# A change to a kernel

A Trainium2 kernel in Tile. Each change is traced through the code before it is run; then its result is given, and at the end why.

## The inputs

From the reference program:

~~~python
D_MODEL = 1024
BATCH = 1
SEQ = 1024
DEPTH = 1
CHUNK = 64
Q_BLOCK = 128
NORM_EPS = 1e-6
DA_HEADS = 4
DA_QK_DIM = 64
DA_V_DIM = 2 * DA_QK_DIM
DA_WIDTH = DA_HEADS * DA_V_DIM
ROPE_THETA = 500000.0
ROT_DIM = DA_QK_DIM // 4
ML_HEADS = 4
ML_DIM = 128
ML_WIDTH = ML_HEADS * ML_DIM
CONV_WIDTH = 4
MIX_WIDTH = DA_WIDTH + ML_WIDTH
D_FF = ((8 * D_MODEL // 3 + 255) // 256) * 256
DA_QK_COLS = DA_HEADS * 2 * DA_QK_DIM
IN_SIZES = (DA_QK_COLS, DA_QK_COLS, DA_WIDTH,
            ML_WIDTH, ML_WIDTH, ML_WIDTH, ML_WIDTH,
            ML_HEADS, ML_HEADS)
IN_WIDTH = sum(IN_SIZES)
kernel_name = "hybrid_diffattn_mlstm_block"
_drawn_inputs = setup_inputs
def setup_inputs(seed: int = 0) -> dict:
    key = jax.random.key(seed)
    ks = jax.random.split(key, 20)
    f32 = jnp.float32
    nrm = lambda k, shape, scale: jax.random.normal(k, shape, f32) * scale
    x = jax.random.normal(ks[0], (BATCH, SEQ, D_MODEL), f32)
    offset = jax.random.randint(ks[1], (BATCH, 1), 0, 64, dtype=jnp.int32) * CHUNK
    positions = offset + jnp.arange(SEQ, dtype=jnp.int32)[None, :]
    gate_b = jnp.stack([
        nrm(ks[2], (DEPTH, ML_HEADS), 0.1),
        jnp.broadcast_to(jnp.linspace(3.0, 6.0, ML_HEADS, dtype=f32), (DEPTH, ML_HEADS))
        + nrm(ks[3], (DEPTH, ML_HEADS), 0.01)], axis=1)
    return {
        "x": x,
        "positions": positions,
        "mix_norm_g": 1.0 + nrm(ks[4], (DEPTH, D_MODEL), 0.02),
        "w_in": nrm(ks[5], (DEPTH, D_MODEL, IN_WIDTH), D_MODEL ** -0.5),
        "da_lambda": nrm(ks[6], (DEPTH, 4, DA_QK_DIM), 0.1),
        "da_subln_g": 1.0 + nrm(ks[7], (DEPTH, DA_V_DIM), 0.02),
        "ml_conv_w": nrm(ks[8], (DEPTH, CONV_WIDTH, 2 * ML_WIDTH), CONV_WIDTH ** -0.5),
        "ml_conv_b": nrm(ks[9], (DEPTH, 2 * ML_WIDTH), 0.01),
        "ml_gate_b": gate_b,
        "ml_norm_g": 1.0 + nrm(ks[10], (DEPTH, ML_WIDTH), 0.02),
        "w_out": nrm(ks[11], (DEPTH, MIX_WIDTH, D_MODEL), MIX_WIDTH ** -0.5),
        "ffn_norm_g": 1.0 + nrm(ks[12], (DEPTH, D_MODEL), 0.02),
        "w_gate": nrm(ks[13], (DEPTH, D_MODEL, D_FF), D_MODEL ** -0.5),
        "w_up": nrm(ks[14], (DEPTH, D_MODEL, D_FF), D_MODEL ** -0.5),
        "w_down": nrm(ks[15], (DEPTH, D_FF, D_MODEL), D_FF ** -0.5),
        "final_norm_g": 1.0 + nrm(ks[16], (D_MODEL,), 0.02),
    }
def setup_inputs(seed=0):
    import zlib
    import numpy as np
    out = dict(_drawn_inputs(seed))
    spreads = {}
    factors = {'mix_norm_g': 2.697,
     'da_subln_g': 15.458,
     'ml_conv_b': 45.075,
     'ml_norm_g': 7.805,
     'ffn_norm_g': 4.541,
     'final_norm_g': 8.185}
    for name, (base, spread) in spreads.items():
        noise = np.random.default_rng([zlib.crc32(name.encode()), seed]).standard_normal(out[name].shape)
        drawn = base * np.exp(spread * noise) if base else spread * noise
        out[name] = __import__('jax').numpy.asarray(drawn.astype(out[name].dtype))
    for name, factor in factors.items():
        out[name] = (out[name] * factor).astype(out[name].dtype)
    return out
~~~

## The kernel

This version passes the check below. Parts that the changes do not touch are left out, as marked.

~~~python
from contextlib import ExitStack
import numpy as np
import concourse.bass as bass
import concourse.tile as tile
from concourse import mybir
from concourse.masks import make_identity
from concourse._compat import with_exitstack
F32 = mybir.dt.float32
F32R = mybir.dt.float32r
BF16 = mybir.dt.bfloat16
I32 = mybir.dt.int32
AF = mybir.ActivationFunctionType
ALU = mybir.AluOpType
AX = mybir.AxisListType
PSUM = bass.MemoryType.PSUM
DRAM = bass.MemoryType.DRAM
P = 128
S = 1024
NT = 8
KC = 8
FC = 22
EPS = 1e-6
NEG = -1e30
INV_FREQ = [float(v) for v in
            np.float32(500000.0) ** (-np.arange(0, 16, 2, dtype=np.float32) / np.float32(16))]
TWO_PI = (6.28125, 0.0019350051879882812, 3.019916050561733e-07)
MAGIC = 12582912.0
PI_CLAMP = 3.1415925
QK_DIM = 64 ** -0.5
ML_K = 0.5 * 128 ** -0.5
RING, RING_A, RING_F = 10, 5, 7
PB = 4
FILL = 0.36
TM0, TM1 = 6, 10
@with_exitstack
def block_kernel(ctx, tc, x, xT, pos, cols, gate_b, lam_in, w_vg, w_mo, w_m, w_qk, w_dv,
# ... lines 37 to 39 left out
    const = ctx.enter_context(tc.tile_pool(name="const", bufs=1))
    dram = ctx.enter_context(tc.tile_pool(name="dram", bufs=1, space=DRAM))
    qk_d = [[dram.tile([P, 512], F32, name=f"qk_d{p}_{t}") for t in range(NT)] for p in range(2)]
    mx_da = [dram.tile([P, 256], F32, name=f"mx_da{t}") for t in range(NT)]
    mx_db = [dram.tile([P, 256], F32, name=f"mx_db{t}") for t in range(NT)]
    mx_ml = dram.tile([P, NT, 512], F32, name="mx_ml")
    og_d = dram.tile([P, NT, 512], F32, name="og_d")
    g_d = [dram.tile([P, S], F32, name=f"g_d{f}") for f in range(FC)]
    x1_d = [dram.tile([P, S], F32, name=f"x1_d{t}") for t in range(NT)]
    h2_d = [dram.tile([P, 4, 512], F32, name=f"h2_d{a}") for a in range(2)]
    ident = const.tile([P, P], F32, name="ident")
    make_identity(nc, ident)
    colt = const.tile([P, 64], F32, name="colt")
# ... lines 53 to 56 left out
    mhalf = const.tile([P, NT], F32, name="mhalf")
    dve.memset(mhalf, -0.5)
    rstd = const.tile([P, NT], F32, name="rstd")
    rstdh = const.tile([P, NT], F32, name="rstdh")
    cosx = const.tile([P, NT, 8], F32, name="cosx")
    sinx = const.tile([P, NT, 8], F32, name="sinx")
    neglam = const.tile([P, 1], F32, name="neglam")
    def rsqrt_of(dst, src):
        pool.tensor_tensor(dst, src, mhalf[:, 0:src.shape[1]], op=ALU.pow)
    def split(hi, lo, src, eng=None):
        act.copy(hi, src)
        (eng or dve).tensor_sub(lo, src, hi.bitcast(F32))
    def split_scaled(hi, lo, src, scale):
        act.mul(hi, src, scale)
        dve.scalar_tensor_tensor(lo, src, scale, hi.bitcast(F32), op0=ALU.mult, op1=ALU.subtract)
    slots = ctx.enter_context(tc.tile_pool(name="slots", bufs=1, reuse_waits="tile"))
    ringa = ctx.enter_context(tc.tile_pool(name="ringa", bufs=RING_A, reuse_waits="tile"))
    ring_n = [0]
    def quads(name):
        return {(hl, kh, u): slots.tile([P, 4, 512], F32R, tag=f"{'AB'[u]}{hl}{kh}", name=f"{name}{hl}{kh}{u}")
                for u in range(2) for kh in range(2) for hl in range(2)}
    def ring_tile(ringb, n_all):
        i = ring_n[0] % n_all
        ring_n[0] += 1
        w = (ringa if i < RING_A else ringb).tile([P, 2, 512], F32R, tag="w", name="w")
        return w[:, 0], w[:, 1]
    def load_k(stage, ringb, src, n, k):
        st = stage.tile([P, n], F32, tag="wst", name="wst")
        sp.dma_start(st, src[:, k, :])
        h, l = (v[:, :n] for v in ring_tile(ringb, RING))
        split(h, l, st)
        return h, l
    def load_w(stage, ringb, src, n):
        return [load_k(stage, ringb, src, n, k) for k in range(KC)]
    def tok_k(ps, hT, t, w, k):
        ts = slice(t % 4 * P, (t % 4 + 1) * P)
        ah, al = (hT[hl, k // 4, t // 4][:, k % 4, ts] for hl in range(2))
        pe.matmul(ps, ah, w[k][0], start=(k == 0), stop=False)
        pe.matmul(ps, ah, w[k][1], start=False, stop=False)
        pe.matmul(ps, al, w[k][0], start=False, stop=(k == KC - 1))
    def token_major(ps, hT, t, w):
        for k in range(KC):
            tok_k(ps, hT, t, w, k)
            yield
    def chain(*gens):
        for g in gens:
            yield from g
    def drain(gen):
        for _ in gen:
            pass
    def mix(main, filler):
        due = 0.0
        for amount in main:
            due += amount
            while due >= 1.0:
                due -= 1.0
                if next(filler, 1) is not None:
                    due = 0.0
    U, L = slice(0, 64), slice(64, 128)
    def attention(pools, dv, finish, order, kbufs):
        big, work, psS, psT = pools
        kk_, qs, avs, lsums, pos_ = {}, {}, {}, {}, {}
        def prep(pr, i):
            if pr not in kk_:
                kk_[pr] = (big.tile([P, 2, S], F32R, name=f"k0_{pr}", tag="k0", bufs=kbufs),
                           big.tile([P, 2, S], F32R, name=f"k1_{pr}", tag="k1", bufs=kbufs))
            k0, k1 = kk_[pr]
            qk = work.tile([P, 512], F32, tag="qk", name="qk")
            sp.dma_start(qk, qk_d[pr][i])
            tp = psT.tile([P, 4, P], F32, tag="t", name="tqk")
            for j in range(4):
                pe.transpose(tp[:, j, :], qk[:, j * P:(j + 1) * P], ident)
            q0 = work.tile([P, 2, P], F32R, tag="q0", name="q0")
            q1 = work.tile([P, 2, P], F32R, tag="q1", name="q1")
            ql = work.tile([P, 2, P], F32R, tag="ql", name="ql")
            tq, tk = tp[:, 0:2, :], tp[:, 2:4, :]
            ts = slice(i * P, (i + 1) * P)
            act.copy(k0[U, :, ts], tk[U])
            act.copy(k1[L, :, ts], tk[L])
            act.copy(q0[U], tq[U])
            act.copy(q0[L], tq[U])
            act.copy(q1[U], tq[L])
            act.copy(q1[L], tq[L])
            dve.tensor_sub(k0[L, :, ts], tk[U], k0[U, :, ts].bitcast(F32))
            dve.tensor_sub(k1[U, :, ts], tk[L], k1[L, :, ts].bitcast(F32))
            dve.tensor_sub(ql[U], tq[U], q0[U].bitcast(F32))
            dve.tensor_sub(ql[L], tq[L], q1[L].bitcast(F32))
            qs[pr, i] = (q0, q1, ql)
            lsums[pr, i] = work.tile([P, 2, 2], F32, tag="lsum", name="lsum", bufs=4)
        def scores(pr, i, h):
# ... lines 147 to 153 left out
            for m in range(2):
                qm, km, hr = (q0, k0, U) if m == 0 else (q1, k1, L)
                s = psS.tile([P, 2, 512], F32, tag="s", name="s")
# ... lines 157 to 161 left out
                mx = work.tile([P, 1], F32, tag="mx", name="mx", bufs=4)
                sv = s[:, 0:nb, :n] if nb == 2 else s[:, 0, :n]
                dve.reduce_max(mx, sv, axis=AX.XY if nb == 2 else AX.X)
                nmx = work.tile([P, 1], F32, tag="nmx", name="nmx", bufs=4)
                dve.tensor_scalar_mul(nmx, mx, -QK_DIM)
                p = work.tile([P, S], F32, tag="p", name="p", bufs=PB)
# ... lines 168 to 170 left out
            rc = work.tile([P, 1], F32, tag="rc", name="rc", bufs=4)
            dve.reciprocal(rc, lsum[:, h, 1:2])
            c1 = work.tile([P, 1], F32, tag="c1", name="c1", bufs=4)
# ... lines 174 to 178 left out
        def transp(pr, i, h):
            av = avs.pop((pr, i, h))
            at = work.tile([P, NT, P], F32, tag="at", name="at", bufs=1)
            for j0 in range(0, i + 1, 4):
                j1 = min(j0 + 4, i + 1)
                tpa = psT.tile([P, 4, P], F32, tag="t", name="tat")
                for j in range(j0, j1):
                    pe.transpose(tpa[:, j - j0, :], av[:, j * P:(j + 1) * P], ident)
                act.copy(at[:, j0:j1, :], tpa[:, 0:j1 - j0, :])
            return at
        def values(pr, i, h, at):
            hh = 2 * pr + h
            po = psT.tile([P, 4, P], F32, tag="t", name="to")
            for j in range(i + 1):
                pe.matmul(po[:, 0, :], at[:, j, :], dv[:, j, hh * P:(hh + 1) * P],
                          start=(j == 0), stop=(j == i))
            ob = work.tile([P, P], F32, tag="ob", name="ob", bufs=4)
            dve.tensor_copy(ob, po[:, 0, :])
            pos_[pr, i, h] = ob
            if h == 0:
                return
            ssq = work.tile([P, 2], F32, tag="ssq", name="ssq")
            for h in range(2):
                junk = work.tile([P, P], BF16, tag="junk", name="junk")
                act.activation(junk, pos_[pr, i, h], AF.Square, accum_out=ssq[:, h:h + 1])
            l0 = lsums[pr, i][:, :, 0]
            l2 = work.tile([P, 2], F32, tag="l2", name="l2")
            dve.tensor_mul(l2, l0, l0)
            dve.tensor_scalar_mul(l2, l2, EPS)
            vv = work.tile([P, 2], F32, tag="vv", name="vv")
            dve.scalar_tensor_tensor(vv, ssq, 1.0 / P, l2, op0=ALU.mult, op1=ALU.add)
            ff = work.tile([P, 2], F32, tag="ff", name="ff")
            rsqrt_of(ff, vv)
            finish[pr](i, [pos_.pop((pr, i, h)) for h in range(2)], ff)
        prepped, last = set(), None
        def need(u):
            if u[:2] not in prepped:
                prepped.add(u[:2])
                with tc.high_priority():
                    prep(*u[:2])
        need(order[0])
        yield order[0], 0
        for x_, u in enumerate(order):
            with tc.high_priority():
                scores(*u)
            yield u, 0
            if x_ + 1 < len(order):
                need(order[x_ + 1])
            if last:
                with tc.high_priority():
                    at = transp(*last)
                yield u, 1
                with tc.high_priority():
                    values(*last, at)
            yield u, 2
            last = u
        with tc.high_priority():
            at = transp(*last)
        yield last, 1
        with tc.high_priority():
            values(*last, at)
    pman = ctx.enter_context(tc.manual_schedule(engines={pe.engine}))
    with ExitStack() as pa:
        hT = quads("hT")
        stage = pa.enter_context(tc.tile_pool(name="stage", bufs=3, reuse_waits="tile"))
        ring = pa.enter_context(tc.tile_pool(name="ringb", bufs=RING - RING_A, reuse_waits="tile"))
        def qk_tiles(pr, psd, work, w, tiles):
            for t in tiles:
                ps = psd.tile([P, 512], F32, tag="d", name="dqk")
                yield from token_major(ps, hT, t, w)
                qt = work.tile([P, 8, 64], F32, tag="qt", name="qt")
                act.mul(qt.rearrange("p a b -> p (a b)"), ps, rstd[:, t:t + 1])
                x1, x2 = qt[:, :, 0:8], qt[:, :, 8:16]
                cb_ = cosx[:, t].unsqueeze(1).broadcast_to([P, 8, 8])
                sb_ = sinx[:, t].unsqueeze(1).broadcast_to([P, 8, 8])
                r = [work.tile([P, 8, 8], F32, tag=f"r{u}", name=f"r{u}") for u in range(4)]
                dve.tensor_tensor(r[0], x1, cb_, op=ALU.mult)
                dve.tensor_tensor(r[1], x2, sb_, op=ALU.mult)
                dve.tensor_tensor(r[2], x2, cb_, op=ALU.mult)
                dve.tensor_tensor(r[3], x1, sb_, op=ALU.mult)
                dve.tensor_sub(x1, r[0], r[1])
                dve.tensor_add(x2, r[2], r[3])
                sp.dma_start(qk_d[pr][t], qt.rearrange("p a b -> p (a b)"))
        with ExitStack() as pm:
            big = pm.enter_context(tc.tile_pool(name="ml_big", bufs=1, side="right"))
            work = pm.enter_context(tc.tile_pool(name="ml_work", bufs=2, side="right"))
            psd = pm.enter_context(tc.tile_pool(name="psd", bufs=4, space=PSUM))
            psm = pm.enter_context(tc.tile_pool(name="psm", bufs=4, space=PSUM))
            ssq = big.tile([P, NT], F32, name="ssq")
            junk = big.tile([P, S], BF16, name="junk")
            po_, wo_ = [], []
            for t in range(NT):
                pool_, tg = (psd, "d") if t < 4 else (psm, "m")
                po_.append(pool_.tile([P, 512], F32, tag=tg, name=f"po{t}"))
            xtags = (("qkT0", 2), ("qkT1", 2), ("n2", 1), ("ogh", 1), ("qkT0", 2), ("qkT1", 2), ("acc", 1),
                     ("n2", 1))
            for k in range(KC):
                st = work.tile([P, S], F32, tag="z", name="xst")
# ... lines 277 to 286 left out
            for t in range(NT):
                xt = work.tile([P, S], F32, tag=xtags[t][0], name="xt", bufs=xtags[t][1])
# ... lines 289 to 296 left out
            for t in range(NT):
                og = work.tile([P, 512], F32, tag="qt", name="og")
                act.activation(og, po_[t], AF.Tanh, scale=rstdh[:, t:t + 1])
                sp.dma_start(og_d[:, t, :], og)
            V = big.tile([P, NT, 4, 129], F32, name="V")
            pool.memset(V[:, :, :, 128:129], 1.0)
            G = big.tile([P, 2, NT, 4], F32, name="G")
            gb = big.tile([P, 8], F32, name="gb")
            sp.dma_start(gb, gate_b.partition_broadcast(P))
            def vg_out(b, t, ps):
                act.mul(V[:, t, 2 * b:2 * b + 2, 0:P],
                        ps[:, 0:256].rearrange("p (h e) -> p h e", e=P), rstd[:, t:t + 1])
                dve.scalar_tensor_tensor(G[:, b, t, :], ps[:, 256:260], rstd[:, t:t + 1],
                                         gb[:, 4 * b:4 * b + 4], op0=ALU.mult, op1=ALU.add)
            for b_ in range(2):
                wv = load_w(stage, ring, w_vg[b_], 260)
                for t in range(NT):
                    ps = psd.tile([P, 512], F32, tag="d", name="dvg")
                    drain(token_major(ps[:, :260], hT, t, wv))
                    vg_out(b_, t, ps)
            pi = big.tile([P, NT], I32, name="pi")
            sp.dma_start(pi, pos)
            pf = big.tile([P, NT], F32, name="pf")
            dve.tensor_copy(pf, pi)
            ang = big.tile([P, NT, 8], F32, name="ang")
            for j in range(8):
                dve.tensor_scalar_mul(ang[:, :, j], pf, INV_FREQ[j])
            kk = big.tile([P, NT, 8], F32, name="kk")
# ... lines 325 to 333 left out
            lv = big.tile([P, 2, 2, 64], F32, name="lv")
            sp.dma_start(lv, lam_in.partition_broadcast(P))
            lp = big.tile([P, 2, 64], F32, name="lp")
            dve.tensor_mul(lp, lv[:, :, 0, :], lv[:, :, 1, :])
            ls = big.tile([P, 2], F32, name="ls")
            dve.reduce_sum(ls, lp, axis=AX.X)
            le = big.tile([P, 2], F32, name="le")
# ... lines 341 to 345 left out
            ones = big.tile([P, P], F32, name="ones")
            pool.memset(ones, 1.0)
            maskb = big.tile([P, 4, P], BF16, name="maskb")
# ... lines 349 to 351 left out
            identb = big.tile([P, P], BF16, name="identb")
            dve.tensor_copy(identb, ident)
            e127 = big.tile([P, P], F32, name="e127")
            pool.affine_select(e127, ones, pattern=[[0, P]], compare_op=ALU.is_equal,
                               fill=0.0, base=-127, channel_multiplier=1)
            sel = work.tile([36, 4, P], F32, tag="w", name="sel")
# ... lines 358 to 362 left out
            selr = big.tile([36, 4, P], F32R, name="selr")
            dve.tensor_copy(selr, sel)
            rbc = big.tile([P, S], F32, name="rbc")
            mhl = big.tile([36, NT * P], F32R, name="mhl")
            gcol = big.tile([P, 3, NT, 4], F32, name="gcol")
            acol, mcol, bcol = gcol[:, 0], gcol[:, 1], gcol[:, 2]
            wi = big.tile([P, NT, 4], F32, name="wi")
            dec = big.tile([P, NT, 4], F32, name="dec")
            wk = big.tile([P, NT, 4], F32, name="wk")
            enm = big.tile([P, NT, 4], F32, name="enm")
            def gates():
                for hf in range(2):
                    pr_ = psm.tile([P, 512], F32, tag="m", name="rb")
                    dg = work.tile([P, 4, P], F32, tag="kt", name="dg")
# ... lines 377 to 382 left out
                lfp = big.tile([P, NT * 4], F32, name="lfp")
                fx = G[:, 1].rearrange("p c h -> p (c h)")
                ee = big.tile([P, NT * 4], F32, name="ee")
                z1 = big.tile([P, NT * 4], F32, name="z1")
                z2 = big.tile([P, NT * 4], F32, name="z2")
# ... lines 388 to 400 left out
                irow = work.tile([4, NT, P], F32, tag="n2", name="irow", bufs=1)
                frow = work.tile([4, NT, P], F32, tag="ogh", name="frow", bufs=1)
                lf3 = lfp.rearrange("p (c h) -> p c h", h=4)
                for src, dst in ((G[:, 0], irow), (lf3, frow)):
                    for hf in range(2):
                        tp = psm.tile([P, 512], F32, tag="m", name="tg")
# ... lines 407 to 410 left out
                rst = work.tile([4, NT, P], F32, tag="acc", name="rst", bufs=1)
                dve.memset(rst, 1.0)
                dve.memset(rst[:, :, 0:1], 0.0)
                brow = work.tile([4, NT, P], F32, tag="z", name="brow")
# ... lines 415 to 421 left out
                zr = work.tile([36, NT * P], F32, tag="z", name="zr")
# ... lines 423 to 428 left out
                tcol = psm.tile([P, 512], F32, tag="m", name="tcol")
# ... lines 430 to 435 left out
                pl = psm.tile([P, 512], F32, tag="m", name="pl")
                pe.matmul(pl[:, 0:64], e127, gcol[:, 1:3].rearrange("p q c h -> p (q c h)"),
                          start=True, stop=True)
                last = big.tile([P, 2, NT, 4], F32, name="last")
                dve.tensor_copy(last.rearrange("p q c h -> p (q c h)"), pl[:, 0:64])
                mpv = big.tile([P, NT, 4], F32, name="mpv")
# ... lines 442 to 454 left out
            def qk_head(h, w):
                out_ = []
                for j in range(2):
                    pss = [psd.tile([P, 512], F32, tag="d", name=f"dm{u}") for u in range(2)]
# ... lines 459 to 468 left out
                    z = work.tile([P, S + 3], F32, tag="z", name="z")
# ... lines 470 to 474 left out
                    acc = work.tile([P, S], F32, tag="acc", name="acc", bufs=1)
# ... lines 476 to 481 left out
                    qT_ = work.tile([P, S], F32, tag=f"qkT{j}", name=f"qkT{j}")
# ... lines 483 to 485 left out
            def ml_scores(h, g, qT, kT):
                gs = slice(g * 512, (g + 1) * 512)
                nm = psm.tile([P, 512], F32, tag="m", name="nm")
                pe.matmul(nm, selr[:, h, :], mhl[:, gs], start=True, stop=False)
                pe.matmul(nm, identb, maskb.rearrange("p c t -> p (c t)"), start=False, stop=True)
                w = work.tile([P, 4, P], F32, tag="w", name="w")
# ... lines 492 to 495 left out
                pK = psm.tile([P, 512], F32, tag="m", name="pK")
                pS = psm.tile([P, 512], F32, tag="m", name="pS")
# ... lines 498 to 503 left out
                kt = work.tile([P, 4, P], F32, tag="kt", name="kt")
                dve.tensor_tensor(kt, pK.rearrange("p (c t) -> p c t", t=P),
                                  wk[:, g * 4:g * 4 + 4, h:h + 1].broadcast_to([P, 4, P]), op=ALU.mult)
                sc = work.tile([P, 4, P], F32, tag="sc", name="sc")
# ... lines 508 to 510 left out
            def ml_chunk(h, cc, qT, kt, sc, n2, Cp):
# ... lines 512 to 514 left out
                if cc < NT - 1:
                    pU = psm.tile([P, 512], F32, tag="m", name="pU")
                    pe.matmul(pU[:, 0:129], kt[:, c, :], V[:, cc, h, :], start=True, stop=True)
                    Cn = work.tile([P, 129], F32, tag="C", name="C", bufs=3)
# ... lines 519 to 523 left out
                if cc > 0:
                    pI = psm.tile([P, 512], F32, tag="m", name="pI")
                    pe.matmul(pI[:, 0:129], qT[:, cs], Cp, start=True, stop=True)
                    tmp = work.tile([P, 129], F32, tag="tmp", name="tmp")
                    act.mul(tmp, pI[:, 0:129], wi[:, cc, h:h + 1])
                pN = psm.tile([P, 512], F32, tag="m", name="pN")
# ... lines 530 to 535 left out
            def mlstm(h, r):
                qT, kT = mqk.pop(h)
                n2 = work.tile([P, NT, 129], F32, tag="n2", name="n2", bufs=1)
# ... lines 539 to 547 left out
                sq8 = work.tile([P, NT], F32, tag="sq8", name="sq8")
                for c in range(NT):
                    act.activation(junk[:, 0:P], n2[:, c, 0:P], AF.Square, accum_out=sq8[:, c:c + 1])
                den = work.tile([P, NT], F32, tag="den", name="den")
# ... lines 552 to 556 left out
                fh = work.tile([P, NT], F32, tag="fh", name="fh")
                rsqrt_of(fh, den)
                ogh = work.tile([P, NT, P], F32, tag="ogh", name="ogh", bufs=1)
# ... lines 560 to 573 left out
            for h in range(2):
                f_ = qk_tiles(0, psd, work, wq, range(4 * h, 4 * h + 4))
                mix(mlstm(h + 2, 32 / 12), f_)
                drain(f_)
        pq = ctx.enter_context(ExitStack())
        dvp = pq.enter_context(tc.tile_pool(name="dvp", bufs=1, side="right", reuse_waits="tile"))
        dv = dvp.tile([P, NT, 512], F32, name="dv")
        big = pq.enter_context(tc.tile_pool(name="at_big", bufs=1, side="right", reuse_waits="tile"))
        work = pq.enter_context(tc.tile_pool(name="at_work", bufs=2, side="right", reuse_waits="tile"))
        pps = ctx.enter_context(ExitStack())
        psd = pps.enter_context(tc.tile_pool(name="psd2", bufs=2, space=PSUM, reuse_waits="tile"))
        psS = pq.enter_context(tc.tile_pool(name="psS", bufs=2, space=PSUM, reuse_waits="tile"))
        psT = pq.enter_context(tc.tile_pool(name="psT", bufs=2, space=PSUM, reuse_waits="tile"))
        qkw = pa.enter_context(tc.tile_pool(name="qkw", bufs=2, reuse_waits="tile"))
        def dv_tiles(w, tiles):
            for t in tiles:
                ps = psd.tile([P, 512], F32, tag="d", name="ddv")
                yield from token_major(ps, hT, t, w)
                act.mul(dv[:, t, :], ps, rstd[:, t:t + 1])
        ready, waiting = [], []
        def finish0(i, po, ff):
            mt = work.tile([P, 2, P], F32, tag="mt0", name="mt0", bufs=1)
            for h in range(2):
                dve.tensor_scalar_mul(mt[:, h, :], po[h], ff[:, h:h + 1])
            sp.dma_start(mx_da[i], mt.rearrange("p h e -> p (h e)"))
        def finish1(i, po, ff):
            mt = work.tile([P, 2, P], F32, tag="mt0", name="mt1", bufs=1)
            for h in range(2):
                dve.tensor_scalar_mul(mt[:, h, :], po[h], ff[:, h:h + 1])
            sp.dma_start(mx_db[i], mt.rearrange("p h e -> p (h e)"))
            waiting.append(i)
        order = [(p, i, h) for p in range(2) for i in range(NT) for h in range(2)]
        head, tail = order[:12], order[12:]
        late = [(0, 6, 0), (0, 6, 1), (0, 7, 0), (1, 0, 0), (0, 7, 1), (1, 0, 1)]
        rest = [u for u in order if u[0] == 1 and u not in late]
        order = order[:12] + late + rest
        steps = attention((big, work, psS, psT), dv, (finish0, finish1), order, 2)
        wd = load_w(stage, ring, w_dv, 512)
        drain(dv_tiles(wd, range(0, 2)))
        wo = {}
        def load_wo(u):
            for kh in range(2):
                for hl in range(2):
                    wo[hl, kh, u] = slots.tile([P, 4, 512], F32R, tag=f"{'AB'[u]}{hl}{kh}", name="wo")
            for k in (4, 5, 6, 7, 0, 1, 2, 3):
                st = stage.tile([P, 512], F32, tag="wst", name="wost")
                sp.dma_start(st, w_out[:, k, u * 512:(u + 1) * 512])
                split_scaled(wo[0, k // 4, u][:, k % 4], wo[1, k // 4, u][:, k % 4], st, gwo[:, k:k + 1])
        def late_fill():
            yield from dv_tiles(wd, range(2, NT))
            wq1 = load_w(stage, ring, w_qk[1], 512)
            yield from qk_tiles(1, psd, qkw, wq1, range(0, 4))
            load_wo(0)
            yield from qk_tiles(1, psd, qkw, wq1, range(4, NT))
            load_wo(1)
        f_ = late_fill()
        due, done = 0.0, False
        while not done:
            u, st = next(steps)
            due += FILL * (u[1] + 3)
            while due >= 1.0 and not done:
                due -= 1.0
                done = next(f_, 1) is not None
    h2p = ctx.enter_context(tc.tile_pool(name="h2p", bufs=1, reuse_waits="tile"))
    h2r = [h2p.tile([P, 4, 512], F32, name=f"h2r{g}", tag=f"h2r{g}") for g in range(2)]
    b12, b22 = h2r
    pb = ctx.enter_context(ExitStack())
    bw = pb.enter_context(tc.tile_pool(name="b_work", bufs=2, reuse_waits="tile"))
    H, hst, late_c = {}, [], []
    def t_slices(c):
        cs = slice(c * P, (c + 1) * P)
        p1, p2 = b12[:, :, cs], b22[:, :, cs]
        tt = bw.tile([P, 4, P], F32, tag="tt", name="tt", bufs=1)
        dve.tensor_sub(tt, p1, hst[0][:, :, cs])
        split(H["t1"][0][:, :, cs], H["t1"][1][:, :, cs], tt)
        dve.tensor_sub(p1, p2, p1)
        split(H["t3"][0][:, :, cs], H["t3"][1][:, :, cs], p1)
        split(H["b22"][0][:, :, cs], H["b22"][1][:, :, cs], p2)
    def t_sums(cs):
        pool.tensor_tensor(hst[0][:, :, cs], hst[0][:, :, cs], b12[:, :, cs], op=ALU.add)
        pool.tensor_tensor(hst[1][:, :, cs], hst[1][:, :, cs], hst[0][:, :, cs], op=ALU.subtract)
    def h2_out(i, h2, ps_tile):
        for g in range(2):
            tp = ps_tile()
            for j in range(4):
                pe.transpose(tp[:, j, :], h2[:, (4 * g + j) * P:(4 * g + j + 1) * P], ident)
            if i < 4:
                dst = bw.tile([P, 4, P], F32, tag="tt", name="ht", bufs=1)
            else:
                dst = h2r[g][:, :, (i - 4) * P:(i - 3) * P]
            if g == 0:
                dve.tensor_tensor(dst, tp, gffn[:, 0:4].unsqueeze(2).broadcast_to([P, 4, P]), op=ALU.mult)
            else:
                for j in range(4):
                    act.mul(dst[:, j], tp[:, j], gffn[:, 4 + j:5 + j])
            if i < 4:
                sp.dma_start(h2_d[g][:, :, i * P:(i + 1) * P], dst)
        if i >= 4:
            if hst:
                t_slices(i - 4)
            else:
                late_c.append(i - 4)
    def d_tile():
        return psd.tile([P, 4, P], F32, tag="d", name="td")
    def out_proj():
        prev = nxt = None
        def load(i):
            mt = bw.tile([P, 8, P], F32, tag="mt", name="mt", bufs=1)
            mf = mt.rearrange("p h e -> p (h e)")
            sp.dma_start(mf[:, 0:256], mx_da[i])
            sp.dma_start(mf[:, 256:512], mx_db[i])
            sp.dma_start(mf[:, 512:1024], mx_ml[:, i, :])
            x1 = bw.tile([P, S], F32, tag="x1", name="x1")
            sp.dma_start(x1, x[i * P:(i + 1) * P, :])
            return [i, x1, mt, {}, 0]
        def poll():
            nonlocal nxt
            if nxt is None:
                if ready:
                    nxt = load(ready.pop(0))
                return
            nxt[4] += 1
            if nxt[4] in (TM0, TM1):
                g = 1 if nxt[4] == TM0 else 0
                tp = d_tile()
                for j in range(4):
                    pe.transpose(tp[:, j, :], nxt[2][:, 4 * g + j, :], ident)
                nxt[3][g] = [v.rearrange("p (j e) -> p j e", e=P) for v in ring_tile(None, RING_A)]
                split(*nxt[3][g], tp)
        while True:
            poll()
            if nxt is None or nxt[4] < TM1:
                yield 0 if nxt is None else None
                continue
            (i, x1, _, mm, _), nxt = nxt, None
            for u in range(2):
                us = slice(u * 512, (u + 1) * 512)
                ps = psd.tile([P, 512], F32, tag="d", name="dwo")
                for n_, k in enumerate((4, 5, 6, 7, 0, 1, 2, 3)):
                    mh, ml = (v[:, k % 4, :] for v in mm[k // 4])
                    wh, wl = (wo[hl, k // 4, u][:, k % 4] for hl in range(2))
                    pe.matmul(ps, mh, wh, start=(n_ == 0), stop=False)
                    pe.matmul(ps, mh, wl, start=False, stop=False)
                    pe.matmul(ps, ml, wh, start=False, stop=(n_ == KC - 1))
                    poll()
                    if n_ == KC - 1:
                        dve.tensor_add(x1[:, us], ps, x1[:, us])
                    yield
                if u == 0 and prev:
                    h2_out(*prev, d_tile)
                    prev = None
                if u == 0 and i == NT - 1:
                    for n, g in (("b11", 0), ("b21", 1)):
                        H[n] = [slots.tile([P, 4, 512], F32R, tag=f"A{hl}{g}", name=n) for hl in range(2)]
                        for q in range(4):
                            split(H[n][0][:, q], H[n][1][:, q], hst[g][:, q])
                    t_sums(slice(0, 384))
            ssq = bw.tile([P, 1], F32, tag="ssq2", name="ssq2")
            sp.dma_start(x1_d[i], x1)
            h2 = bw.tile([P, S], F32, tag="h2", name="h2", bufs=1)
            act.activation(h2, x1, AF.Square, accum_out=ssq)
            dve.tensor_scalar(ssq, ssq, 1.0 / S, EPS, op0=ALU.mult, op1=ALU.add)
            rs = bw.tile([P, 1], F32, tag="rs", name="rs")
            rsqrt_of(rs, ssq)
            dve.tensor_scalar_mul(h2, x1, rs)
            prev = (i, h2)
            if i == NT - 1:
                out_last.append(prev)
                return
    out_last = []
    f_ = out_proj()
    for u, st in steps:
        if st == 0:
            ready += waiting
            waiting.clear()
        due += FILL * (u[1] + 3)
        while due >= 1.0:
            due -= 1.0
            if next(f_) == 0:
                due = 0.0
    ready += waiting
    pq.close()
    wst = ctx.enter_context(tc.tile_pool(name="wst", bufs=2, side="right", reuse_waits="tile"))
    phb = ExitStack()
    hpb = phb.enter_context(tc.tile_pool(name="hpb", bufs=1, side="right", reuse_waits="tile"))
    for n in ("t1", "t3", "b22"):
        H[n] = [hpb.tile([P, 4, 512], F32R, name=f"{n}{hl}") for hl in range(2)]
    phs = ExitStack()
    hs = phs.enter_context(tc.tile_pool(name="hst", bufs=1, side="right", reuse_waits="tile"))
    for g in range(2):
        hst.append(hs.tile([P, 4, 512], F32, name=f"hst{g}"))
        sp.dma_start(hst[g], h2_d[g])
    for c in late_c:
        t_slices(c)
    drain(f_)
    pps.close()
    psg = ctx.enter_context(tc.tile_pool(name="psg", bufs=2, space=PSUM, reuse_waits="tile"))
    def mul12(ps, w, h, first):
        for k in range(4):
            ks = slice(k * P, (k + 1) * P)
            sk = dict(skip_group_check=not first)
            pe.matmul(ps, w[0][:, ks], h[0][:, k, :], start=first and k == 0, stop=False, **sk)
            pe.matmul(ps, w[0][:, ks], h[1][:, k, :], start=False, stop=False, **sk)
            pe.matmul(ps, w[1][:, ks], h[0][:, k, :], start=False, stop=k == 3, **sk)
    ringc = None
    def wsplit(src):
        h, l = ring_tile(ringc, RING_F if ringc else RING_A)
        split(h, l, src)
        return h, l
    sgs = {}
    def bank(q):
        return psg.tile([P, 512], F32, tag=f"g{q}", name=f"g{q}")
    def unit(j, m, seq):
        st = wst.tile([P, 4, 512], F32, tag="st", name="st")
        sp.dma_start(st, w_gu[j, m])
        a11, a12, a21, a22 = (st[:, q] for q in range(4))
        s1 = s2 = u2 = u3 = c22 = c21 = None
        bk = {}
        for step in seq:
            if step == 1:
                bk[0] = bank(0)
                mul12(bk[0], wsplit(a11), H["b11"], True)
            elif step == 5:
                s1 = fw[0].tile([P, 512], F32, tag="s1", name="s1")
                dve.tensor_add(s1, a21, a22)
                bk[3] = bank(3)
                mul12(bk[3], wsplit(s1), H["t1"], True)
            elif step == 6:
                s2 = fw[0].tile([P, 512], F32, tag="s2", name="s2")
                dve.tensor_sub(s2, s1, a11)
                bk[1] = bank(1)
                mul12(bk[1], wsplit(s2), H["t2"], True)
                dve.tensor_add(u2, u2, bk[1])
            elif step == 7:
                dve.tensor_sub(a11, a11, a21)
                bk[2] = bank(2)
                mul12(bk[2], wsplit(a11), H["t3"], True)
                u3 = fw[0].tile([P, 512], F32, tag="u3", name="u3")
                dve.tensor_add(u3, u2, bk[2])
                c22 = u3
                dve.tensor_add(c22, u3, bk[3])
            elif step == 2:
                mul12(bk[0], wsplit(a12), H["b21"], False)
            elif step == 4:
                mul12(bk[2], wsplit(a22), H["t4"], False)
                c21 = fw[0].tile([P, 512], F32, tag="c21", name="c21")
                dve.tensor_add(c21, u2, bk[2])
            elif step == 3:
                dve.tensor_sub(s2, a12, s2)
                mul12(bk[3], wsplit(s2), H["b22"], False)
                dve.tensor_add(u2, u2, bk[3])
            if step == 1:
                yield
                u2 = fw[0].tile([P, 512], F32, tag="u2", name="u2")
                act.copy(u2, bk[0])
            else:
                yield
        res = (bk[0], u2, c21, c22)
        if m == 0:
            sg = h2p.tile([P, 4, 512], F32, tag=f"h2r{j % 2}", name="sg")
            for q, c in enumerate(res):
                act.activation(sg[:, q], c, AF.Tanh, scale=0.5)
                dve.scalar_tensor_tensor(sg[:, q], sg[:, q], 1.0, c, op0=ALU.add, op1=ALU.mult)
            sgs[j] = sg
        else:
            sg = sgs.pop(j)
            for q, c in enumerate(res):
                dve.tensor_mul(sg[:, q], sg[:, q], c)
                sp.dma_start(g_d[2 * j + q // 2][:, (q % 2) * 512:(q % 2 + 1) * 512], sg[:, q])
    seq0 = (1, 2, 5, 6, 7, 4, 3)
    fw = []
    two = [unit(0, m, seq0) for m in range(2)]
    for u in two:
        next(u)
    h2_out(*out_last[0], lambda: psg.tile([P, 4, P], F32, tag="g3", name="th2l"))
    t_sums(slice(384, 512))
    for n, g in (("t2", 0), ("t4", 1)):
        H[n] = [slots.tile([P, 4, 512], F32R, tag=f"B{hl}{g}", name=n) for hl in range(2)]
        for q in range(4):
            split(H[n][0][:, q], H[n][1][:, q], hst[g][:, q])
    phs.close()
    pb.close()
    pfw = ctx
    fw.append(pfw.enter_context(tc.tile_pool(name="f_work", bufs=2, reuse_waits="tile")))
    ringc = pfw.enter_context(tc.tile_pool(name="ringc", bufs=RING_F - RING_A, reuse_waits="tile"))
    for _ in range(len(seq0)):
        for u in two:
            next(u, None)
    for j in range(1, FC // 2):
        for m in range(2):
            drain(unit(j, m, (1, 5, 6, 7, 2, 4, 3)))
    phb.close()
    f2 = ctx.enter_context(tc.tile_pool(name="f2", bufs=1, side="right", reuse_waits="tile"))
    fg = f2.tile([P, S], F32, name="fg")
    sp.dma_start(fg, fng.partition_broadcast(P))
    for hf in range(2):
        ys = [[psg.tile([P, 512], F32, tag=f"g{t}", name=f"y{t}{c}") for c in range(2)] for t in range(4)]
        xs = []
        for t in range(4):
            xs.append(f2.tile([P, S], F32, tag=f"xs{t}", name=f"xs{t}"))
            sp.dma_start(xs[t], x1_d[hf * 4 + t])
        def load_f(f):
            ws = wst.tile([P, 4, 512], F32, tag="st", name="ws")
            sp.dma_start(ws[:, 0:2].rearrange("p a b -> p (a b)"), w_dn[f])
            sp.dma_start(ws[:, 2], g_d[f][:, hf * 512:(hf + 1) * 512])
            tg = ("A{}0", "B{}0", "A{}1", "B{}1")[f % 4]
            h, l = (slots.tile([P, 4, 512], F32R, tag=tg.format(hl), name="fhl") for hl in range(2))
            for q in range(2):
                split_scaled(h[:, q], l[:, q], ws[:, q], 0.5)
            split(h[:, 2], l[:, 2], ws[:, 2])
            return h, l
        def mm_f(f, t, rr, cs):
            h, l = rr
            tt = slice(t * P, (t + 1) * P)
            gh, gl = h[:, 2, tt], l[:, 2, tt]
            for c in cs:
                pe.matmul(ys[t][c], gh, h[:, c], start=f == 0, stop=False)
                pe.matmul(ys[t][c], gh, l[:, c], start=False, stop=False)
            for c in cs:
                pe.matmul(ys[t][c], gl, h[:, c], start=False, stop=f == FC - 1)
        for f in range(FC - 4):
            rr = load_f(f)
            for t in range(4):
                mm_f(f, t, rr, (0, 1))
        rrs = [load_f(f) for f in range(FC - 4, FC)]
        for t in range(4):
            yt = xs[t]
            ssq = f2.tile([P, 2], F32, tag="ssq", name="ssqf", bufs=2)
            jk = f2.tile([P, S], BF16, tag="jk", name="jk", bufs=2)
            for c in range(2):
                for n_, rr in enumerate(rrs):
                    mm_f(FC - 4 + n_, t, rr, (c,))
                cs = slice(c * 512, (c + 1) * 512)
                dve.tensor_add(yt[:, cs], yt[:, cs], ys[t][c])
                act.activation(jk[:, cs], yt[:, cs], AF.Square, accum_out=ssq[:, c:c + 1])
                dve.tensor_mul(yt[:, cs], yt[:, cs], fg[:, cs])
            s2 = f2.tile([P, 1], F32, tag="s2", name="s2f", bufs=2)
            dve.tensor_scalar(s2, ssq[:, 0:1], ssq[:, 1:2], 1.0 / S, op0=ALU.add, op1=ALU.mult)
            dve.tensor_scalar_add(s2, s2, EPS)
            rf = f2.tile([P, 1], F32, tag="rf", name="rf", bufs=2)
            rsqrt_of(rf, s2)
            i = hf * 4 + t
            act.mul(yt[:, 0:512], yt[:, 0:512], rf)
            sp.dma_start(out[i * P:(i + 1) * P, 0:512], yt[:, 0:512])
            dve.tensor_scalar_mul(yt[:, 512:S], yt[:, 512:S], rf)
            sp.dma_start(out[i * P:(i + 1) * P, 512:S], yt[:, 512:S])
_OUT_SHAPE = (1024, 1024)
def _chunks(w):
    k, n = w.shape
    return w.reshape(k // P, P, n).transpose(1, 0, 2)
# ... lines 924 to 933 left out
    dq, dk, dv, mq, mk, mv, mo = (wc[:, :, i * 512:(i + 1) * 512] for i in range(7))
# ... lines 935 to 956 left out
def kernel(**inputs):
# ... lines 958 to 961 left out
    for name, v in _layout(**inputs).items():
        v = np.ascontiguousarray(v)
        arrays[f"in_{name}"] = v
        args.append(nc.dram_tensor(f"in_{name}", v.shape, mybir.dt.from_np(v.dtype),
                                   kind="ExternalInput").ap())
    args.append(nc.dram_tensor("out_0", _OUT_SHAPE, F32, kind="ExternalOutput").ap())
# ... lines 968 to 972 left out
~~~

## The check

Each version is built for the chip and then run in the instruction-level simulator with its race detector on. The run must end, and the outputs must be finite and agree with the reference within bounds. A version can fail by a data race, a semaphore race, a deadlock, NaN or inf, wrong values, a read of memory that it has not written, or a refusal by the build. The simulator fills memory that was never written with NaN and refuses most reads of bytes that still belong to an earlier tile. Tile gives a tile its slot at its first write; tiles of one tag take their slots in the order in which the code first writes them, while other ready work may be reordered; a deadlock over slots is found when the kernel is built.

## Change 1, to the kernel above

~~~diff
--- before.py
+++ after.py
@@ -31,7 +31,9 @@
 RING, RING_A, RING_F = 10, 5, 7
 PB = 4
 FILL = 0.36
-TM0, TM1 = 6, 10
+TM0, TM1, TH = 6, 10, 3
+ORDER = ((0, 0), (0, 1), (0, 2), (0, 3), (0, 4), (1, 0), (0, 5), (1, 1), (1, 2), (0, 6), (1, 3), (0, 7),
+         (1, 4), (1, 5), (1, 6), (1, 7))
 @with_exitstack
 def block_kernel(ctx, tc, x, xT, pos, cols, gate_b, lam_in, w_vg, w_mo, w_m, w_qk, w_dv,
                  w_out, w_gu, w_dn, fng, out):
@@ -113,7 +115,7 @@
                 if next(filler, 1) is not None:
                     due = 0.0
     U, L = slice(0, 64), slice(64, 128)
-    def attention(pools, dv, finish, order, kbufs):
+    def attention(pools, dv, finish, order, kbufs, ensure):
         big, work, psS, psT = pools
         kk_, qs, avs, lsums, pos_ = {}, {}, {}, {}, {}
         def prep(pr, i):
@@ -214,6 +216,7 @@
         def need(u):
             if u[:2] not in prepped:
                 prepped.add(u[:2])
+                ensure("qk", u)
                 with tc.high_priority():
                     prep(*u[:2])
         need(order[0])
@@ -228,6 +231,7 @@
                 with tc.high_priority():
                     at = transp(*last)
                 yield u, 1
+                ensure("dv", last)
                 with tc.high_priority():
                     values(*last, at)
             yield u, 2
@@ -590,6 +594,7 @@
                 ps = psd.tile([P, 512], F32, tag="d", name="ddv")
                 yield from token_major(ps, hT, t, w)
                 act.mul(dv[:, t, :], ps, rstd[:, t:t + 1])
+                made["dv"] = t + 1
         ready, waiting = [], []
         def finish0(i, po, ff):
             mt = work.tile([P, 2, P], F32, tag="mt0", name="mt0", bufs=1)
@@ -602,14 +607,17 @@
                 dve.tensor_scalar_mul(mt[:, h, :], po[h], ff[:, h:h + 1])
             sp.dma_start(mx_db[i], mt.rearrange("p h e -> p (h e)"))
             waiting.append(i)
-        order = [(p, i, h) for p in range(2) for i in range(NT) for h in range(2)]
-        head, tail = order[:12], order[12:]
-        late = [(0, 6, 0), (0, 6, 1), (0, 7, 0), (1, 0, 0), (0, 7, 1), (1, 0, 1)]
-        rest = [u for u in order if u[0] == 1 and u not in late]
-        order = order[:12] + late + rest
-        steps = attention((big, work, psS, psT), dv, (finish0, finish1), order, 2)
+        order = [(p, i, h) for p, i in ORDER for h in range(2)]
+        made = {"qk": 0, "dv": 0}
+        def ensure(kind, u):
+            while (kind == "dv" or u[0]) and made[kind] <= u[1]:
+                next(f_)
+        steps = attention((big, work, psS, psT), dv, (finish0, finish1), order, 2, ensure)
         wd = load_w(stage, ring, w_dv, 512)
-        drain(dv_tiles(wd, range(0, 2)))
+        next(steps)
+        drain(dv_tiles(wd, range(0, 1)))
+        next(steps)
+        drain(dv_tiles(wd, range(1, 2)))
         wo = {}
         def load_wo(u):
             for kh in range(2):
@@ -622,10 +630,11 @@
         def late_fill():
             yield from dv_tiles(wd, range(2, NT))
             wq1 = load_w(stage, ring, w_qk[1], 512)
-            yield from qk_tiles(1, psd, qkw, wq1, range(0, 4))
-            load_wo(0)
-            yield from qk_tiles(1, psd, qkw, wq1, range(4, NT))
-            load_wo(1)
+            for t in range(NT):
+                yield from qk_tiles(1, psd, qkw, wq1, (t,))
+                made["qk"] = t + 1
+                if t % 4 == 3:
+                    load_wo(t // 4)
         f_ = late_fill()
         due, done = 0.0, False
         while not done:
@@ -639,7 +648,7 @@
     b12, b22 = h2r
     pb = ctx.enter_context(ExitStack())
     bw = pb.enter_context(tc.tile_pool(name="b_work", bufs=2, reuse_waits="tile"))
-    H, hst, late_c = {}, [], []
+    H, hst, late_c, td_pool = {}, [], [], [psd]
     def t_slices(c):
         cs = slice(c * P, (c + 1) * P)
         p1, p2 = b12[:, :, cs], b22[:, :, cs]
@@ -674,7 +683,7 @@
             else:
                 late_c.append(i - 4)
     def d_tile():
-        return psd.tile([P, 4, P], F32, tag="d", name="td")
+        return td_pool[0].tile([P, 4, P], F32, tag="d", name="td")
     def out_proj():
         prev = nxt = None
         def load(i):
@@ -717,25 +726,28 @@
                     pe.matmul(ps, ml, wh, start=False, stop=(n_ == KC - 1))
                     poll()
                     if n_ == KC - 1:
-                        dve.tensor_add(x1[:, us], ps, x1[:, us])
+                        with tc.high_priority():
+                            dve.tensor_add(x1[:, us], ps, x1[:, us])
+                    if n_ == TH and u == 1 and prev:
+                        h2_out(*prev, d_tile)
+                        prev = None
                     yield
-                if u == 0 and prev:
-                    h2_out(*prev, d_tile)
-                    prev = None
                 if u == 0 and i == NT - 1:
                     for n, g in (("b11", 0), ("b21", 1)):
                         H[n] = [slots.tile([P, 4, 512], F32R, tag=f"A{hl}{g}", name=n) for hl in range(2)]
                         for q in range(4):
                             split(H[n][0][:, q], H[n][1][:, q], hst[g][:, q])
-                    t_sums(slice(0, 384))
+                    for c in range(3):
+                        t_sums(slice(c * P, (c + 1) * P))
             ssq = bw.tile([P, 1], F32, tag="ssq2", name="ssq2")
             sp.dma_start(x1_d[i], x1)
-            h2 = bw.tile([P, S], F32, tag="h2", name="h2", bufs=1)
-            act.activation(h2, x1, AF.Square, accum_out=ssq)
-            dve.tensor_scalar(ssq, ssq, 1.0 / S, EPS, op0=ALU.mult, op1=ALU.add)
-            rs = bw.tile([P, 1], F32, tag="rs", name="rs")
-            rsqrt_of(rs, ssq)
-            dve.tensor_scalar_mul(h2, x1, rs)
+            with tc.high_priority():
+                h2 = bw.tile([P, S], F32, tag="h2", name="h2", bufs=1)
+                act.activation(h2, x1, AF.Square, accum_out=ssq)
+                dve.tensor_scalar(ssq, ssq, 1.0 / S, EPS, op0=ALU.mult, op1=ALU.add)
+                rs = bw.tile([P, 1], F32, tag="rs", name="rs")
+                rsqrt_of(rs, ssq)
+                dve.tensor_scalar_mul(h2, x1, rs)
             prev = (i, h2)
             if i == NT - 1:
                 out_last.append(prev)
@@ -753,6 +765,8 @@
                 due = 0.0
     ready += waiting
     pq.close()
+    px = ExitStack()
+    td_pool[0] = px.enter_context(tc.tile_pool(name="psx", bufs=2, space=PSUM, reuse_waits="tile"))
     wst = ctx.enter_context(tc.tile_pool(name="wst", bufs=2, side="right", reuse_waits="tile"))
     phb = ExitStack()
     hpb = phb.enter_context(tc.tile_pool(name="hpb", bufs=1, side="right", reuse_waits="tile"))
@@ -766,6 +780,7 @@
     for c in late_c:
         t_slices(c)
     drain(f_)
+    px.close()
     pps.close()
     psg = ctx.enter_context(tc.tile_pool(name="psg", bufs=2, space=PSUM, reuse_waits="tile"))
     def mul12(ps, w, h, first):
@@ -787,7 +802,7 @@
         st = wst.tile([P, 4, 512], F32, tag="st", name="st")
         sp.dma_start(st, w_gu[j, m])
         a11, a12, a21, a22 = (st[:, q] for q in range(4))
-        s1 = s2 = u2 = u3 = c22 = c21 = None
+        s1 = u2 = u3 = c22 = c21 = None
         bk = {}
         for step in seq:
             if step == 1:
@@ -799,10 +814,9 @@
                 bk[3] = bank(3)
                 mul12(bk[3], wsplit(s1), H["t1"], True)
             elif step == 6:
-                s2 = fw[0].tile([P, 512], F32, tag="s2", name="s2")
-                dve.tensor_sub(s2, s1, a11)
+                dve.tensor_sub(s1, s1, a11)
                 bk[1] = bank(1)
-                mul12(bk[1], wsplit(s2), H["t2"], True)
+                mul12(bk[1], wsplit(s1), H["t2"], True)
                 dve.tensor_add(u2, u2, bk[1])
             elif step == 7:
                 dve.tensor_sub(a11, a11, a21)
@@ -819,8 +833,8 @@
                 c21 = fw[0].tile([P, 512], F32, tag="c21", name="c21")
                 dve.tensor_add(c21, u2, bk[2])
             elif step == 3:
-                dve.tensor_sub(s2, a12, s2)
-                mul12(bk[3], wsplit(s2), H["b22"], False)
+                dve.tensor_sub(s1, a12, s1)
+                mul12(bk[3], wsplit(s1), H["b22"], False)
                 dve.tensor_add(u2, u2, bk[3])
             if step == 1:
                 yield
@@ -845,17 +859,19 @@
     two = [unit(0, m, seq0) for m in range(2)]
     for u in two:
         next(u)
-    h2_out(*out_last[0], lambda: psg.tile([P, 4, P], F32, tag="g3", name="th2l"))
+    with tc.high_priority():
+        h2_out(*out_last[0], lambda: psg.tile([P, 4, P], F32, tag="g3", name="th2l"))
+    pb.close()
+    fw.append(ctx.enter_context(tc.tile_pool(name="f_work", bufs=2, reuse_waits="tile")))
+    ringc = ctx.enter_context(tc.tile_pool(name="ringc", bufs=RING_F - RING_A, reuse_waits="tile"))
+    for u in two:
+        next(u)
     t_sums(slice(384, 512))
     for n, g in (("t2", 0), ("t4", 1)):
         H[n] = [slots.tile([P, 4, 512], F32R, tag=f"B{hl}{g}", name=n) for hl in range(2)]
         for q in range(4):
             split(H[n][0][:, q], H[n][1][:, q], hst[g][:, q])
     phs.close()
-    pb.close()
-    pfw = ctx
-    fw.append(pfw.enter_context(tc.tile_pool(name="f_work", bufs=2, reuse_waits="tile")))
-    ringc = pfw.enter_context(tc.tile_pool(name="ringc", bufs=RING_F - RING_A, reuse_waits="tile"))
     for _ in range(len(seq0)):
         for u in two:
             next(u, None)
@@ -891,18 +907,19 @@
                 pe.matmul(ys[t][c], gh, l[:, c], start=False, stop=False)
             for c in cs:
                 pe.matmul(ys[t][c], gl, h[:, c], start=False, stop=f == FC - 1)
-        for f in range(FC - 4):
+        n_last = 2 + hf
+        for f in range(FC - n_last):
             rr = load_f(f)
             for t in range(4):
                 mm_f(f, t, rr, (0, 1))
-        rrs = [load_f(f) for f in range(FC - 4, FC)]
+        rrs = [load_f(f) for f in range(FC - n_last, FC)]
         for t in range(4):
             yt = xs[t]
             ssq = f2.tile([P, 2], F32, tag="ssq", name="ssqf", bufs=2)
             jk = f2.tile([P, S], BF16, tag="jk", name="jk", bufs=2)
             for c in range(2):
                 for n_, rr in enumerate(rrs):
-                    mm_f(FC - 4 + n_, t, rr, (c,))
+                    mm_f(FC - n_last + n_, t, rr, (c,))
                 cs = slice(c * 512, (c + 1) * 512)
                 dve.tensor_add(yt[:, cs], yt[:, cs], ys[t][c])
                 act.activation(jk[:, cs], yt[:, cs], AF.Square, accum_out=ssq[:, c:c + 1])
~~~

### Trace

1. Hunks in order.
 - Constants: `TH` = 3 and `ORDER` are new.
 - `attention` gains `ensure`, called before `prep` and before `values`.
 - `dv_tiles` sets `made["dv"]`. The unit order comes from `ORDER`, and two `next(steps)` calls are mixed into the first dv tiles.
 - `late_fill` goes tile by tile, setting `made["qk"]`; `load_wo(t // 4)` runs at t = 3 and 7.
 - `d_tile` draws from `td_pool[0]`, first psd, then a new PSUM pool psx (tag "d", 2 bufs) opened after `pq.close()`.
 - `out_proj`: `h2_out(*prev, d_tile)` moves from the end of u == 0 to u == 1, n_ == TH. `t_sums` becomes three 128-column calls. Some work becomes high priority.
 - `unit`: s2 is folded into s1.
 - Before the gate/up loop, `pb.close()` and the f_work and ringc pools move earlier, and each unit gets one more `next(u)`.
 - Down projection: the last batch is 2 or 3 f instead of 4.

2. Is `f_` bound when `ensure` runs early? The first `next(steps)` calls `ensure("qk", (0,0,0))`. `kind == "dv" or u[0]` is 0, so the loop never runs. The second `next(steps)` only runs `scores(0,0,0)`. The first "dv" call comes with last = (0,0,0), in the main loop, when `f_` is late_fill and made["dv"] is 2. In the phase where `f_` is out_proj, late_fill has ended, so both counts are 8 and 8 <= 7 is false; out_proj is not advanced by `ensure`.

3. Do reads of dv and qk_d follow their writes? `values` reads dv tiles 0..i, and `ensure` forces made["dv"] > i. For (1,0), `ensure` runs late_fill until made["qk"] is 1, which is set after `sp.dma_start(qk_d[pr][t], ...)` of tile 0 was traced. All dv tiles precede `load_w(... w_qk[1] ...)`, so ring slots of wd are reused after their last reader. `load_wo(0)` takes the A slots after t = 3, and no A reader of hT follows. Closed.

4. Does `ORDER` finish pair 0 before pair 1 for each i? (0,0) to (0,4) precede (1,0); (0,5) precedes (1,1); (0,6) precedes (1,3); (0,7) precedes (1,4). So when `finish1` appends i, mx_da[i] is written. The i values are appended as 0..7. k0 and k1 have two bufs for two pairs. The interior of `scores` is left out; within a pair, i rises as before.

5. Does `steps` run out before late_fill? The filler has 6*8 + 8*8 = 112 yields. The units through (0,4) give 2.16*(3+4+5+6+7) = 54. Then (1,0) gives 6.5, (0,5) 17.3, (1,1) 8.6, (1,2) 10.8 and (0,6) 19.4, in all about 117, and `ensure` only hastens it. Late_fill ends near (0,6).

6. hst is loaded from h2_d after the loop, so is `h2_out` for row 3 traced by then? The remaining units give about 108 calls: (1,3) 13, (0,7) 21.6, (1,4) 15.1, (1,5) 17.3, (1,6) 19.4, (1,7) 21.6. Row 3 is output in row 4 at u = 1, n_ = 3, about 11 + 64 + 12 = 87 calls in. Row 4 is ready during (1,5), before it is wanted. This appears to fit, with some margin.

7. The moved `h2_out` against `t_sums`. By hand, for the last rows:
 - Row 6 ends with `prev = (i, h2)`, that is (6, h2).
 - Row 7, u = 0: n_ runs 0..7. The test `n_ == TH and u == 1 and prev` is false each time. prev is still (6, h2).
 - Then `if u == 0 and i == NT - 1:` runs: the b11 and b21 splits, then `for c in range(3): t_sums(slice(c * P, (c + 1) * P))`.
 - Row 7, u = 1, n_ = 3: `h2_out(6, ...)` runs.

 What does `t_sums` read at c = 2? `hst[0][:, :, cs]` and `b12[:, :, cs]`, with cs = 256:384. b12 is h2r[0]. Its writer is `dst = h2r[g][:, :, (i - 4) * P:(i - 3) * P]`, and columns 256:384 belong to i = 6. That write is traced only later, at u = 1.

8. Could another writer have filled those columns first? Rows 4 and 5 write columns 0:128 and 128:256. Row 7 writes 384:512. `t_slices(c)` overwrites p1 only inside the same column block, and `t_slices(2)` is called from `h2_out(6)`. The `for c in late_c` loop covers only rows already output. The sg tiles of tag h2r come later. So no writer of h2r[0] columns 256:384 exists before `t_sums` at c = 2.

9. Can scheduling save it? Tile draws dependencies from traced order: the pool read comes first, and the later dve write of `dst` in `h2_out(6)` becomes a write after a read, held until the read is done. The high priority blocks do not reverse that. In the old code `if u == 0 and prev: h2_out(...)` stood just before the sums, and that was the producer now lost. The read therefore meets h2r[0] bytes that this tile never wrote; they lie where the phase before kept pools such as stage and ringb, or are unwritten.

10. A second effect: `t_slices(2)` then takes `p1 - hst[0]` after hst[0] columns 256:384 were already changed, so t1 would be wrong as well. This comes behind the bad read.

11. The remaining places.
 - psx: after `pq.close()` the four psS banks and two psT banks are free, and psx needs two. `px.close()` precedes `pps.close()`.
 - `unit`: s1 = a21+a22, then s1-a11, then a12-s1, each used by `wsplit` before being overwritten; step 7 changes a11 after step 6 in both sequences.
 - The second `next(u)` runs the u2 copy and step 2, needing fw, ringc and H["b21"], all present.
 - `n_last` is 2 or 3: f runs to 19 or 18, and the tags rotate over four slot pairs, enough for the two or three of the last batch. First and last flags use f == 0 and FC - 1 = 21, reached by FC - n_last + n_.

12. Weighing: the read in step 7 is certain on every schedule, since the tracing order itself is wrong. It lies on the Pool engine in `t_sums` for row 7 and is met before the values it corrupts reach any output. The simulator would be expected to stop there on memory never written or still another tile's; NaN is the next likeliest label, and wrong values follow if neither is caught. The forecast is a read of unwritten or stale bytes.

Verdict before the run: it reads memory that it has not written, or goes out of bounds (chance of passing: 3 in 100).

### Result

The version read memory that it had not written, or went out of bounds.

~~~text
RuntimeError: Attempt to read data for sbuf tensor h2r0_4567 (id: 779) accessed memory that's potentially conflicting with
  - w_3602 (line 83, id: 552)
  - wost_4549 (line 627, id: 776)
  - wost_4553 (line 627, id: 777)
  - wost_4557 (line 627, 
~~~

## Trying a fix

Step 7 found it. `h2r0_4567` (id 779) is b12, whose columns 256:384 are unwritten; the owners there are ring tile `w_3602` (line 83) and stage tiles `wost_4549`, `wost_4553` and `wost_4557` (line 627). The list is cut. Only the c = 2 sum must follow `h2_out(6)`.

~~~diff
--- before.py
+++ after.py
@@ -732,4 +732,6 @@
                         h2_out(*prev, d_tile)
                         prev = None
+                        if i == NT - 1:
+                            t_sums(slice(256, 384))
                     yield
                 if u == 0 and i == NT - 1:
@@ -738,5 +740,5 @@
                         for q in range(4):
                             split(H[n][0][:, q], H[n][1][:, q], hst[g][:, q])
-                    for c in range(3):
+                    for c in range(2):
                         t_sums(slice(c * P, (c + 1) * P))
             ssq = bw.tile([P, 1], F32, tag="ssq2", name="ssq2")
~~~

Columns 256:384 now see the b11 and b21 splits, the write of row 6, `t_slices(2)` and then the sum, all before the t2 and t4 splits. Columns below 256 come from rows 4 and 5, output earlier. No tile is added. The remaining risk is a fault hidden behind the first: row 3 must reach h2_d before hst loads, where the count leaves over twenty filler calls, or a race in the moved pools. Chance of passing: 88 in 100.

The patched version passed the check.

The run confirms that the build and the check accept the new order; the patched version was not run on a chip. The patch cures the fault: row 6's write and `t_slices(2)` now precede the c = 2 sum. It gives up that sum's place at the end of u == 0. No other place needs it. "the owners there are" overstates: the message calls the tiles "potentially conflicting" and prints no column block.

## Why change 1 failed

The rule is that a read sees only writes made earlier in the code, because Tile draws its dependencies in that order. Before the change, `h2_out` stood just before `t_sums(slice(0, 384))` and protected these lines. A chip would be harmed (not run): the Pool add would take stale bytes, and t1 would then be computed from an altered hst[0].

The trace in hindsight. Steps 7 and 8 decided it, and both hold. Step 9's guess that the bytes belong to "stage and ringb" agrees with the message.

Step 5 is false in "give 2.16*(3+4+5+6+7) = 54": two yields of 1.08 are spent by the early `next(steps)`, so 51.84, and "about 117" becomes 114.48. Step 6 is false in "about 108 calls": the closing `yield last, 1` adds 3.6, so 111.6, and about 12 more come from the part of (0,6) left after late_fill ends, since `ensure("qk", (1, 0, 0))` runs late_fill about 11 calls ahead. Its "before it is wanted" is then false too: row 4 enters `ready` after about 70 calls, while `poll` first looks for it at about call 59, so row 3 is output a few calls later than 87 but still well inside the total. None of these changes a conclusion.

Step 10's second fault is real by the code, and the patched version does not have it. Steps 4 and 6 leaned on the left-out interior of `scores` and on approximate timing; the patched version's pass supports both conclusions.

To carry over. When a change delays a producer call inside a software-pipelined loop, run the last trip by hand and check that each consumer still anchored to the old place reads only column blocks already written, and that values the producer itself needs are not updated before it.
